# A change to a kernel

A Trainium2 kernel in raw Bass. Each change is traced through the code before it is run; then its result is given, and at the end why.

## The inputs

From the reference program:

~~~python
D_MODEL = 1024
BATCH = 1
SEQ = 256
DEPTH = 2
CTX_LEN = 256
GRID_W = 64
MIX_WIDTH = D_MODEL
A_WIDTH = MIX_WIDTH // 2
A_GROUPS = 4
A_GROUP_CH = A_WIDTH // A_GROUPS
A_CHUNK = 128
NA_HEADS = 8
NA_HEAD_DIM = (MIX_WIDTH - A_WIDTH) // NA_HEADS
NA_WIDTH = NA_HEADS * NA_HEAD_DIM
NA_WIN_ROWS = 8
NA_WIN_COLS = 16
O_NA_Q = 2 * A_WIDTH
O_NA_K = O_NA_Q + NA_WIDTH
O_NA_V = O_NA_K + NA_WIDTH
AB_IN_WIDTH = O_NA_V + NA_WIDTH
FN_WIDTH = MIX_WIDTH // 2
FN_GROUPS = 4
FN_GROUP_CH = FN_WIDTH // FN_GROUPS
GLA_HEADS = 4
GLA_VAL_WIDTH = MIX_WIDTH - FN_WIDTH
GLA_KEY_WIDTH = GLA_VAL_WIDTH // 2
GLA_DK = GLA_KEY_WIDTH // GLA_HEADS
GLA_DV = GLA_VAL_WIDTH // GLA_HEADS
GLA_LOW_RANK = 16
GLA_GATE_TEMP = 16.0
GLA_CHUNK = 64
O_Q = FN_WIDTH
O_K = O_Q + GLA_KEY_WIDTH
O_V = O_K + GLA_KEY_WIDTH
O_G = O_V + GLA_VAL_WIDTH
O_A = O_G + GLA_VAL_WIDTH
CD_IN_WIDTH = O_A + 2 * GLA_LOW_RANK
FFN_HIDDEN = -(-8 * D_MODEL // (3 * 256)) * 256
ROPE_BASE = 10000.0
RMS_EPS = 1e-6
def setup_inputs(seed=0):
    out = dict(first_inputs(seed))
    for name, value in second_inputs(seed + 1).items():
        if name != "x":
            out[name + "_2"] = value
    return out
def setup_inputs(seed=0):
    import zlib
    import numpy as np
    out = dict(_drawn_inputs(seed))
    spreads = {}
    factors = {'ab_sgu_norm_w': 4.17,
     'ab_sgu_b': 4.471,
     'ab_rel_bias': 4.228,
     'cd_decay_b_fwd': 5.575,
     'cd_decay_b_bwd': 6.329,
     'cd_head_norm_w': 4.107,
     'ev_ckv_gain_2': 6.802,
     'ev_sinks_2': 52.553,
     'od_pe_k_2': 37.632,
     'od_pe_v_2': 4.453}
    for name, (base, spread) in spreads.items():
        noise = np.random.default_rng([zlib.crc32(name.encode()), seed]).standard_normal(out[name].shape)
        drawn = base * np.exp(spread * noise) if base else spread * noise
        out[name] = jnp.asarray(drawn.astype(out[name].dtype))
    for name, factor in factors.items():
        out[name] = (out[name] * factor).astype(out[name].dtype)
    return out
~~~

## The kernel

This version passes the check below. Parts that the changes do not touch are left out, as marked.

~~~python
from contextlib import ExitStack
import itertools
import math
import numpy as np
import concourse.bass as bass
from concourse import mybir
F32 = mybir.dt.float32
U32 = mybir.dt.uint32
F32R = mybir.dt.float32r
BF16 = mybir.dt.bfloat16
ALU = mybir.AluOpType
ACT = mybir.ActivationFunctionType
AX_X = mybir.AxisListType.X
P = 128
D = 1024
DC = D // P
SEQ = 256
CTX = 256
TT = SEQ + CTX
FFN = 2816
FC = FFN // P
# ... lines 22 to 24 left out
LARGE = 3e38
# ... lines 26 to 28 left out
TILES = 16
SLOT = TILES * P
RING = 6
BANKS = 8
# ... lines 33 to 53 left out
SLOTS_ADA = 16 * DC // TILES
# ... lines 55 to 63 left out
SLOTS_FFN = FC * 3 * DC // TILES
SLOTS_MOE = EXPERTS * (FE // P) * 3 * DC // TILES
SLOTS_EXPERT = SLOTS_MOE // EXPERTS
FFN_AT = [SLOTS_ADA + 10 + 4]
# ... lines 68 to 74 left out
    def up(self, name, n=1):
        self.count[name] = self.count.get(name, 0) + n
        v = self.count[name]
        return v + self.i * self.per[name] if self.i is not None and name in self.per else v
    def enter(self, i, per):
        self.i, self.per, self.before = i, per, dict(self.count)
# ... lines 81 to 86 left out
def build(nc, stream, ada_stream, c_rows, small, x_t, ctx_t, mem_t, ab_bias, sgu, t5_bias, band_bias, cmp_bias, out):
    with ExitStack() as ctx:
        def sb(name, cols, dt=F32):
            return ctx.enter_context(nc.sbuf_tensor(name, [P, cols], dt))
        sems = {}
        def sem(name):
            if name not in sems:
                sems[name] = ctx.enter_context(nc.semaphore(name))
            return sems[name]
        with ExitStack() as plain:
            ring, hs, arena = (plain.enter_context(nc.sbuf_tensor(name, [P, cols], F32)) for name, cols in (
# ... lines 98 to 100 left out
        ring_part, hs_part = sb("ring_part", RING * SLOT, F32R), sb("h_part", DC * TT, F32R)
# ... lines 102 to 113 left out
        filler = sb("filler", SEQ, BF16)
        PS = [ctx.enter_context(nc.psum_tensor(f"bank{i}", [P, 512], F32)) for i in range(BANKS)]
        xv = xs[:, :].rearrange("p (c t) -> p c t", c=DC)
        hv = hs[:, :].rearrange("p (c t) -> p c t", c=DC)
        h_part = hs_part[:, :].rearrange("p (c t) -> p c t", c=DC)
        modv = mod[:, :].rearrange("p (l n s) -> p l n s", l=2, n=48)
        scalev = mod_scale[:, :].rearrange("p (l m c s) -> p l m c s", l=2, m=2, c=DC)
        def small_at(name, pattern=None, **dims):
            a, w = COL[name]
            v = consts[:, a:a + w]
            return v.rearrange(pattern, **dims) if pattern else v
        ident, ones = small_at("ident"), small_at("ones")
        neg_sinks = neg_sink[:, :].rearrange("p (g i) -> p g i", g=2)
        def area(at, cols, pattern=None, **dims):
            assert at + cols <= ARENA, (at, cols)
            v = arena[:, at:at + cols]
            return v.rearrange(pattern, **dims) if pattern else v
        def part_area(at, cols, pattern=None, **dims):
            v = arena_part[:, at:at + cols]
            return v.rearrange(pattern, **dims) if pattern else v
# ... lines 134 to 140 left out
        cmpv = area(CMPB, 512, "p (q h n) -> p q h n", q=2, h=16)
# ... lines 142 to 148 stand in the diff
        ada_row = area(4096, 2048)
# ... lines 150 to 177 left out
        slot_high = [part_area(13312 + SLOT * i, SLOT) for i in range(2)]
        next_high = part_area(10240, DC * SEQ, "p (c t) -> p c t", c=DC)
        cd_high = part_area(6144, DC * TT, "p (c t) -> p c t", c=DC)
        lowrank_high, lowrank_low = (part_area(12288 + 256 * i, 256, "p (c n) -> p c n", c=DC) for i in range(2))
        def next_slot_high(j, slots, at=8192):
            first = FFN_AT[j] + SLOTS_FFN
            highs = {first + 1 + i: slot_high[(first + i) % 2] for i in range(slots - 1)}
            return highs | {first: part_area(at, SLOT)}
# ... lines 186 to 194 stand in the diff
        g_silu = area(2560, 1024, "p (h t) -> p h t", h=4)
# ... lines 196 to 198 left out
        states = area(8192, 2048, "p (d c n e) -> p d c n e", d=2, c=2, n=4)
        qe = area(10240, 1024, "p (d c t) -> p d c t", d=2, c=2)
# ... lines 201 to 228 left out
        q_oT = area(0, 2048, "p (c t) -> p c t", c=8)
        kcT, vcT, ksT, kwT = (area(2048 + 256 * i, 256) for i in range(4))
# ... lines 231 to 240 stand in the diff
                      hv[:, 4:8, SEQ:TT].rearrange("p (t j) e -> p t j e", t=2)]
        x_tok_high = part_area(0, 2048, "p (t e) -> p t e", t=2)
        x_tok_low = part_area(2048, 2048, "p (t e) -> p t e", t=2)
# ... lines 244 to 275 left out
        X2 = slice(0, SEQ)
# ... lines 277 to 283 left out
        def full(b):
            return sem(f"bank_full{b}")
        def free(b):
            return sem(f"bank_free{b}")
# ... lines 288 to 301 left out
            def next_bank(self):
                b = self.round % BANKS
                self.round += 1
                return self.fill(b)
# ... lines 306 to 322 left out
            def emptied(self):
                return self._nth(self.turn - 1)
            def filled(self):
                return self._nth(self.turn - 1) + 1
            def freed(self, turn):
                return free(self._turn(turn)[0]), self._nth(turn) + 1
            def all_freed(self, first, n):
                return [self.freed(t) for t in range(max(first, first + n - BANKS), first + n)]
# ... lines 331 to 378 left out
        def products(book, w, n_out, rhs, cols, kc=DC, ready=None, after=None):
# ... lines 380 to 406 left out
        def token_steps(book, w, lhs, tiles, n=2, cols=512):
# ... lines 408 to 420 left out
        def keep_busy(book, n, cols=SEQ):
# ... lines 422 to 437 left out
        def sum_pe(book, name, at, cols, chunks=DC):
# ... lines 439 to 456 left out
        def rstd_pe(book, cols, busy=0):
# ... lines 458 to 460 left out
        def root_act(book, cols, eps_at, n=D):
# ... lines 462 to 477 left out
        def squares_act(book, cols, ready, sq=None):
# ... lines 479 to 513 left out
        def residual_dve(book, l, m, sides, between=None):
# ... lines 515 to 575 left out
        def norm_act(book, n, highs=None, sq=None, before=None):
# ... lines 577 to 613 left out
                        .then_inc(sem("ln_ready"), 1)
# ... lines 615 to 623 left out
                        .then_inc(sem("ln_ready"), 1)
            return shift_stream
        def norm_dve(book, n, evict, ahead, add, between=None, highs=None):
# ... lines 627 to 641 left out
                ahead(c, guess).then_inc(sem("begun"), 1)
# ... lines 643 to 654 left out
            book.eng.wait_ge(sem("begun"), begun)
# ... lines 656 to 707 left out
        def ln_pe(book, ready, at=X2):
# ... lines 709 to 721 left out
        def ln_act(book, n, at=X2):
# ... lines 723 to 741 left out
        def ln_residual_dve(book, between=None):
# ... lines 743 to 754 left out
        def split_slot(book, n, i, used=None, per=RING, highs=None, cols=SLOT):
            if used is not None:
                book.eng.wait_ge(sem("slots_used"), used if i is None else used + i * per)
            landed = 16 * (n // RING + 1)
            book.eng.wait_ge(sem(f"slot_landed{n % RING}"), landed if i is None else landed + i * (16 * per // RING))
            at = slice(n % RING * SLOT, n % RING * SLOT + cols)
            high = (highs[n] if highs else slot_high[n % 2])[:, 0:cols]
            round_dve(book, high, ring[:, at])
            low_dve(ring_part[:, at], ring[:, at], high).then_inc(sem("slot_split"), 1)
        def slot_high_act(book, n, highs, fresh=False, used=None):
            if not fresh:
                book.eng.wait_ge(sem("slots_used"), n if used is None else used)
            book.eng.wait_ge(sem(f"slot_landed{n % RING}"), 16 * (n // RING + 1))
            nc.scalar.activation(highs[n], ring[:, n % RING * SLOT:(n % RING + 1) * SLOT], ACT.Copy)\
                .then_inc(sem("slot_rounded"), 1)
        def slot_low_dve(book, n, highs):
            at = slice(n % RING * SLOT, (n % RING + 1) * SLOT)
            book.eng.wait_ge(sem("slot_rounded"), book.up("slot_rounded"))
            low_dve(ring_part[:, at], ring[:, at], highs[n]).then_inc(sem("slot_split"), 1)
        def next_slots_act(book, j, highs, back=DC + 1):
# ... lines 775 to 787 left out
        def half_low_dve(book, n, highs, part):
            cols = SLOT // 2
            if part == 0:
                book.eng.wait_ge(sem("slot_rounded"), book.up("slot_rounded"))
            at = slice(n % RING * SLOT + part * cols, n % RING * SLOT + (part + 1) * cols)
            ins = low_dve(ring_part[:, at], ring[:, at], highs[n][:, part * cols:(part + 1) * cols])
            if part:
                ins.then_inc(sem("slot_split"), 1)
        def mixed_act(book, high):
            book.eng.wait_ge(*book.freed(book.turn - 1))
            for c in range(DC):
                nc.scalar.activation(high[:, c, :], hv[:, c, X2], ACT.Copy).then_inc(sem("mixed_high"), 1)
        def mixed_low_dve(book, high, n, highs):
            for c in range(DC):
                book.eng.wait_ge(sem("mixed_high"), book.up("mixed_high"))
                low_dve(h_part[:, c, X2], hv[:, c, X2], high[:, c, :]).then_inc(sem("mixed_split"), 1)
            split_slot(book, n + 2, None, highs=highs)
            def between(c):
                if c == 3:
                    split_slot(book, n + 3, None, used=n + 3, highs=highs)
            return between
        def rms_split_act(book, l, m, sides, ready, sq=None):
# ... lines 810 to 820 left out
        def rms_split_dve(book, l, m, sides, high=None, spread=None):
# ... lines 822 to 841 left out
        def ln_act_split(book, n, high=None):
# ... lines 843 to 846 left out
            nc.scalar.activation(mean[:, :], PS[b][:, 0:SEQ // 4], ACT.Identity, scale=1.0 / D).then_inc(free(b), 1)
# ... lines 848 to 866 left out
                        .then_inc(sem("ln_ready"), 1)
            return shift_stream
        def ln_dve(book, n, split=False, at=X2, high=None, gap=None):
# ... lines 870 to 895 left out
        def split_product(book, w, out_ap, high, low, start, stop, tile=None, highs=None):
            first = w.t % TILES == 0 if tile is None else tile == 0
            if first:
                book.eng.wait_ge(sem("slot_split"), book.up("slot_split"))
# ... lines 900 to 908 left out
        def split_products(book, w, n_out, high, low, cols, highs, ready="in_split", after=None):
            pair = []
            for n in range(2):
                pair.append(book.next_bank())
                book.eng.wait_ge(free(pair[-1]), book.emptied())
            for k in range(DC):
                book.eng.wait_ge(sem(ready), book.up(ready))
                for n, b in enumerate(pair):
                    m = split_product(book, w, PS[b][:, 0:cols], high[:, k, 0:cols], low[:, k, 0:cols],
                                      k == 0, k == DC - 1, tile=n * DC + k, highs=highs)
                    if k == DC - 1:
                        m.then_inc(full(b), 1)
            w.t += TILES
            if after:
                for n in range(2):
                    after(n, book.turn - 2 + n)
            more_split_products(book, w, n_out - 2, high, low, cols, highs, after)
        def more_split_products(book, w, n_out, high, low, cols, highs, after=None):
            for n in range(n_out):
                b = book.next_bank()
                book.eng.wait_ge(free(b), book.emptied())
                for k in range(DC):
                    m = split_product(book, w, PS[b][:, 0:cols], high[:, k, 0:cols], low[:, k, 0:cols],
                                      k == 0, k == DC - 1, highs=highs)
                m.then_inc(full(b), 1)
                if after:
                    after(n + 2, book.turn - 1)
        def split_token_products(book, w, high, low, tiles, highs, n=2, cols=512):
# ... lines 937 to 944 left out
                    book.eng.wait_ge(sem("slot_split"), book.up("slot_split"))
# ... lines 946 to 958 left out
        def ffn_block_pe(book, w, low, cols, nf, first_use=False, after=None):
# ... lines 960 to 1005 left out
        def ffn_block_act(book, cols, nf, down_turns=DC):
# ... lines 1007 to 1014 left out
        def ffn_block_dve(book, cols, nf, n, i, ahead, between=None, final=None, chunks=DC):
# ... lines 1016 to 1046 left out
        def ffn_pe(book, w, low, cols, after=None):
# ... lines 1048 to 1056 left out
        def ffn_act(book, cols, before_rest=None, rest_turns=DC):
# ... lines 1058 to 1064 left out
        def ffn_begin_dve(book, j, cols, more=None, clear=True, at=(1, 4)):
# ... lines 1066 to 1073 left out
        def ffn_dve(book, j, cols, keep, final=None, in_loop=None, in_rest=None):
# ... lines 1075 to 1094 left out
        def score_bank(n):
            return n % 4
# ... lines 1097 to 1100 left out
        def score_at(n, cols, skip=0):
            at = AT + STEP // 2 * (n % 6) + skip
            return area(at, cols)
# ... lines 1104 to 1145 left out
        def attention_act(book, steps):
            for what, a in order(len(steps)):
# ... lines 1148 to 1180 left out
                elif st["outs"]:
                    b = book.fill(out_bank(a))
                    book.eng.wait_ge(full(b), book.filled())
                    if st["late"]:
                        for dst, out, factor in st["outs"]:
                            nc.scalar.activation(dst, factor, ACT.Copy).then_inc(sem("out_factor"), 1)
# ... lines 1187 to 1190 left out
        def attention_dve(book, steps):
# ... lines 1192 to 1199 left out
                book.eng.wait_ge(sem("dve_step"), book.up("dve_step"))
            def scale(a):
# ... lines 1202 to 1211 left out
                    nc.vector.tensor_reduce(total, segs, AX_X, ALU.add).then_inc(sem("dve_step"), 1)
# ... lines 1213 to 1216 left out
                nc.vector.reciprocal(r, total).then_inc(sem("dve_step"), 1)
                step_done()
                if st["gate"] is not None:
                    gate = st["gate"]
                    rg = r if len(gate.shape) == 2 else r.rearrange("p (u n) -> p u n", u=gate.shape[1])
                    nc.vector.tensor_tensor(rg, rg, gate, ALU.mult).then_inc(sem("dve_step"), 1)
# ... lines 1223 to 1226 left out
            for what, a in order(len(steps)):
                st = steps[a]
# ... lines 1229 to 1235 stand in the diff
                    taken = []
                    for u, unit in enumerate(units):
                        b = book.fill(score_bank(unit["n"]))
# ... lines 1239 to 1262 left out
                            ins.then_inc(sem("dve_step"), 1)
                            step_done()
                            nc.vector.tensor_scalar(least, least, st["scale"], None, ALU.mult)\
# ... lines 1266 to 1276 left out
                            ins.then_inc(sem("dve_step"), 1)
# ... lines 1278 to 1304 left out
        def step(a, units, n, seg, scale, outs, extra=0, gate=None, mask=None, sink=None, joint=False, keep=None,
                 halves=True, copy_dve=False, late=None):
            whole_seg = score_at(units[0]["n"], n * (seg + extra)).rearrange("p (n k) -> p n k", n=n)
            sink_at = whole_seg[:, :, seg:seg + 1] if sink is not None else None
            used = whole_seg[:, :, 0:seg + 1] if sink is not None else whole_seg[:, :, 0:seg]
            direct = units[0]["direct"] is not None
            return dict(units=units, n=n, segs=used, scale=scale, outs=outs, gate=gate, mask=mask,
                        sink=sink, sink_at=sink_at, joint=joint, keep=keep, halves=halves, copy_dve=copy_dve, late=late,
                        direct=direct, fused=not (direct or joint or mask is not None))
        def unit(n, scores, turns, values, fills=(), direct=None):
            return dict(n=n, scores=scores, turns=turns, values=values, fills=fills, direct=direct)
        def segments(buf, n):
            return buf.rearrange("p (n k) -> p n k", n=n)
        def columns(buf, n):
            return [buf[:, P * j:P * (j + 1)] for j in range(n)]
        def bank_at(b, n, k):
            return PS[b][:, 0:n * k].rearrange("p (n k) -> p n k", n=n)
        def half(h):
            return slice(64 * h, 64 * h + 64)
# ... lines 1324 to 1383 left out
        def band_steps():
            steps = []
            for t, first in ((1, 0), (1, 2), (0, 0)):
# ... lines 1387 to 1389 left out
                for g in range(2):
                    n = 2 * a + g
                    b, r = score_bank(n), half(g)
                    buf = segments(score_at(2 * a, heads * (seg + 1), g * heads * (seg + 1)), heads)
                    units.append(unit(
# ... lines 1395 to 1399 left out
                        fills=[(buf[:, i, 0:seg], bank_at(b, heads, seg)[:, i, :],
# ... lines 1401 to 1408 left out
        def cross_steps(layer):
            xk, xvv = mem_keys[layer], mem_values[layer]
            steps = []
            for h in range(4):
                b, o = score_bank(h), out_bank(h)
                one = unit(
# ... lines 1415 to 1419 left out
                steps.append(step(h, [one], 2, SEQ, 128 ** -0.5, [(hv[:, h, X2], PS[o][:, X2])], copy_dve=True))
            return steps
# ... lines 1422 to 1440 stand in the diff
                    a, units = len(steps), []
                    o, nk = out_bank(a), P * (t + 1)
                    for g in range(2):
# ... lines 1444 to 1446 left out
                        buf = segments(flat, 2 * heads)
                        values, fills = [], []
                        for i in range(heads):
# ... lines 1450 to 1456 stand in the diff
                                       for m in range(2) for k in range(t + 1)]
                            fills += [(buf[:, 2 * i + m, :], bank_at(b, 2 * heads, nk)[:, 2 * i + m, :],
# ... lines 1459 to 1463 left out
                    gate = gates[:, t, :].rearrange("p (g i n) -> p g i n", g=2, n=3)[:, :, i0:i0 + heads, 1:3]
                    gate = gate.rearrange("p g i n -> p g (i n)") if heads == 1 else gate
# ... lines 1466 to 1468 left out
        marks = {}
        @block.tensor
        def _(pe):
# ... lines 1472 to 1488 left out
# ... lines 1489 to 1494 stand in the diff
# ... lines 1495 to 1522 left out
            for n in range(TILES):
                columns, rows = PS[b][:, 2 * n:2 * n + 2], ada_row[0:2, n * P:(n + 1) * P]
# ... lines 1525 to 1655 left out
            values = mem_value_products()
# ... lines 1657 to 1666 left out
            for h in range(4):
# ... lines 1668 to 1672 left out
                                             attT[:, d, h, t, :], start=d == 0, stop=d == 1)
# ... lines 1674 to 1688 stand in the diff
                turns.append((b, bk.emptied()))
            (sums, sums_free), *spreads = turns[:3]
            begun = turns[3:]
            tiles = [w.tiles(TILES)[0] for _ in range(2)]
# ... lines 1693 to 1745 left out
            def small_token_products(name, n):
                b = bk.next_bank()
                pe.wait_ge(free(b), bk.emptied())
                sw = small_at(name, "p (c n) -> p c n", c=DC)
                for t in range(2):
                    for k in range(DC):
                        m = nc.tensor.matmul(PS[b][:, t * n:(t + 1) * n], xv[:, k, t * P:(t + 1) * P], sw[:, k, :],
                                             start=k == 0, stop=k == DC - 1)
                m.then_inc(full(b), 1)
# ... lines 1755 to 1798 left out
            def cross(n):
                keep_busy(bk, 1)
                products(bk, w, 4, x_x, SEQ, ready=lambda k: pe.wait_ge(sem("ln_ready"), bk.up("ln_ready")))
# ... lines 1802 to 1806 left out
            bk.up("ln_ready", 8)
            keep_busy(bk, 2)
# ... lines 1809 to 1818 stand in the diff
                b = bk.next_bank()
                pe.wait_ge(free(b), bk.emptied())
                for q in range(32):
                    s, jj, r = q // TILES, q % TILES, 32 * (q % 4)
                    m = nc.tensor.matmul(PS[b][r:r + 32, 0:P], blk[:, kv, q, :], parts[s][:, jj * P:(jj + 1) * P],
                                         start=q < 4, stop=q >= 28)
# ... lines 1825 to 1837 stand in the diff
            for g in range(2):
                m = nc.tensor.matmul(PS[b][half(g), 0:15], small_at("w2_k"), hid[0][:, g, 0:15], start=True, stop=True)
# ... lines 1840 to 1842 left out
            for j in range(4):
                for g in range(2):
# ... lines 1845 to 1850 stand in the diff
            normed(lambda after: split_products(bk, w, DC, od_mixed, h_part, SEQ, od_out_high, ready="mixed_split",
# ... lines 1852 to 1854 left out
            pair = []
            for t in range(2):
# ... lines 1857 to 1863 stand in the diff
                                         start=k == 0, stop=k == DC - 1)
                    if k == DC - 1:
                        m.then_inc(full(b), 1)
            for t in range(2):
                for hc in range(2):
                    b = bk.next_bank()
                    pe.wait_ge(free(b), bk.emptied())
                    for c in range(4):
# ... lines 1872 to 1877 stand in the diff
            nc.tensor.matmul(PS[b][:, 0:8], small_at("earlier"), e_one[:, 0, :], start=True, stop=True)
            nc.tensor.matmul(PS[b][:, 8:16], ones, e_one[:, 0, :], start=True, stop=False)
# ... lines 1880 to 1885 stand in the diff
# ... lines 1886 to 2030 left out
        def _(act):
            bk = Book(act)
            def to(dst, func=ACT.Copy, rows=slice(0, P), cols=TT, scale=1.0):
                b = bk.next_bank()
                act.wait_ge(full(b), bk.filled())
                nc.scalar.activation(dst, PS[b][rows, 0:cols], func, scale=scale).then_inc(free(b), 1)
# ... lines 2037 to 2195 left out
            for c in range(DC):
# ... lines 2197 to 2200 left out
                nc.scalar.activation(next_high[:, c, :], xv[:, c, X2], ACT.Copy).then_inc(sem("in_high"), 1)
# ... lines 2202 to 2229 left out
            def split_high(n, i=None):
# ... lines 2231 to 2234 left out
                nc.scalar.activation(high, ring[:, where], ACT.Copy).then_inc(sem("moe_high"), 1)
# ... lines 2236 to 2243 left out
            bk.up("in_split", 6 * DC)
# ... lines 2245 to 2259 stand in the diff
            cross(4)
# ... lines 2261 to 2267 left out
            def gathered():
                for n, b in enumerate(GATHER_BANKS):
                    bk.fill(b)
                    act.wait_ge(full(b), bk.filled())
                    dst = (x_e_high if n < 4 else x_e_low)[:, 2 * (n % 4):2 * (n % 4) + 2, :]
# ... lines 2273 to 2287 left out
            with nc.scalar.Fori(0, times) as i:
# ... lines 2289 to 2302 left out
                def down_high(e, n):
                    b = bk.fill(4 + n)
                    act.wait_ge(full(b), bk.filled())
                    nc.scalar.activation(acc_high[:, n * 512:(n + 1) * 512], PS[b][:, :], ACT.Copy,
                                         scale=slot_gate[:, e:e + 1]).then_inc(sem("acc_high"), 1)
# ... lines 2308 to 2332 left out
        def _(dve):
            bk = Book(dve)
            def to(dst, rows=slice(0, P), cols=TT):
                b = bk.next_bank()
                dve.wait_ge(full(b), bk.filled())
                nc.vector.tensor_copy(dst, PS[b][rows, 0:cols]).then_inc(free(b), 1)
# ... lines 2339 to 2347 left out
                nc.vector.tensor_tensor(values, values, biases, ALU.add).then_inc(sem("dve_step"), 1)
                dve.wait_ge(sem("dve_step"), bk.up("dve_step"))
# ... lines 2350 to 2390 left out
            nc.vector.reciprocal(stats[:, 20:24], stats[:, 20:24]).then_inc(sem("dve_step"), 1)
            dve.wait_ge(sem("dve_step"), bk.up("dve_step"))
# ... lines 2393 to 2533 left out
                    nc.vector.scalar_tensor_tensor(z, z, 0.0, soft[:, d, c, :], ALU.min, ALU.subtract).then_inc(sem("dve_step"), 1)
                    dve.wait_ge(sem("dve_step"), bk.up("dve_step"))
# ... lines 2536 to 2555 left out
                dve.wait_ge(sem("dve_step"), bk.up("dve_step"))
                nc.vector.tensor_tensor(x, x, rope_tmp[:, c, :], ALU.add).then_inc(sem("dve_step"), 1)
                dve.wait_ge(sem("dve_step"), bk.up("dve_step"))
# ... lines 2559 to 2604 left out
                                ins.then_inc(sem("dve_step"), 1)
                                dve.wait_ge(sem("dve_step"), bk.up("dve_step"))
# ... lines 2607 to 2623 left out
                        ins.then_inc(sem("dve_step"), 1)
                        dve.wait_ge(sem("dve_step"), bk.up("dve_step"))
# ... lines 2626 to 2689 left out
                    nc.vector.max(top8[:, t, :], src).then_inc(sem("dve_step"), 1)
                    dve.wait_ge(sem("dve_step"), bk.up("dve_step"))
                    nc.vector.match_replace(wk, top8[:, t, :], src, -3e38).then_inc(sem("dve_step"), 1)
                    dve.wait_ge(sem("dve_step"), bk.up("dve_step"))
                nc.vector.tensor_tensor(wk, wk, s, ALU.is_equal).then_inc(sem("dve_step"), 1)
                dve.wait_ge(sem("dve_step"), bk.up("dve_step"))
                nc.vector.tensor_scalar(wk, wk, NEG, None, ALU.mult).then_inc(sem("dve_step"), 1)
# ... lines 2697 to 2707 left out
            between = mixed_low_dve(bk, ev_mixed, EV_OUT, ev_out_high)
# ... lines 2709 to 2717 left out
            def keep_x(c):
                if c == 0:
                    dve.wait_ge(sem("ln_ready"), 2 * DC)
# ... lines 2721 to 2724 left out
            def level_x(c, guess):
                return nc.vector.tensor_tensor(xv[:, c, X2], xv[:, c, X2], PS[guess][:, X2], ALU.subtract)
# ... lines 2727 to 2750 stand in the diff
                    win = bass.AP(part.tensor, part.offset, [list(part.ap[0]), [1, 32], [16, 15]])
                    emb = small_at(pe_name)[half(g), :].rearrange("p (q z) -> p q z", z=1)
# ... lines 2753 to 2779 stand in the diff
            def split_low(n):
                dve.wait_ge(sem("moe_high"), bk.up("moe_high"))
                where, high = moe_slot(n)
                low_dve(ring_part[:, where], ring[:, where], high).then_inc(sem("moe_split"), 1)
# ... lines 2784 to 2812 left out
            def x_low(n):
                b = bk.order[x_first + n][0]
                dve.wait_ge(sem("x_tok_high"), bk.up("x_tok_high"))
                t, cols = n // 2, slice(n % 2 * 512, (n % 2 + 1) * 512)
                nc.vector.tensor_tensor(x_tok_low[:, t, cols], PS[b][:, :], x_tok_high[:, t, cols].bitcast(F32),
                                        ALU.subtract).then_inc(free(b), 1)
# ... lines 2819 to 2834 left out
            x_low(1)
            dve.wait_ge(sem("chosen"), bk.up("chosen", 2))
# ... lines 2837 to 2842 stand in the diff
                for t in range(2):
# ... lines 2844 to 2852 left out
            nc.vector.tensor_scalar(whole[:, 0:1], passes_f[:, 1:2], float(EXPERTS), None, ALU.add)\
# ... lines 2854 to 2860 stand in the diff
            nc.vector.tensor_scalar(w1, e, 1.0, None, ALU.add).then_inc(sem("dve_step"), 1)
# ... lines 2862 to 2878 left out
            dve.wait_ge(sem("ln_ready"), 5 * DC)
# ... lines 2880 to 2946 left out
        def _(pool):
            pool.dma_start(consts[:, 0:N_EARLY], small[:, 0:N_EARLY]).then_inc(sem("small_landed"), 16)
            nc.gpsimd.memset(filler[:, :], 1.0).then_inc(sem("filler_set"), 1)
# ... lines 2950 to 2972 left out
            pool.wait_ge(sem("in_split"), marks["cd_normed"])
# ... lines 2974 to 2979 left out
            for t in range(2):
                pool.wait_ge(sem("score_added"), 8 * (t + 1))
                nc.gpsimd.affine_select(out=idx_score[:, t, :], in_=idx_score[:, t, :], compare_op=ALU.is_ge,
                                        fill=NEG, base=t * P, pattern=[[-1, SEQ]], channel_multiplier=1)\
# ... lines 2984 to 2994 stand in the diff
# ... lines 2995 to 3024 left out
            sp.wait_ge(sem("ln_ready"), LN_EVENTS)
            sp.dma_start(out.rearrange("p (c t) -> p c t", c=DC), xv[:, :, SEQ:TT]).then_inc(sem("out_stored"), 16)
            sp.wait_ge(sem("out_stored"), 16)
def _by_column(w):
    k, n = w.shape
    return w.reshape(k // P, P, n // P, P).transpose(2, 0, 1, 3).reshape(-1, P, P)
def _by_row(w):
    k, n = w.shape
    return w.reshape(k // P, P, n // P, P).transpose(0, 2, 1, 3).reshape(-1, P, P)
# ... lines 3034 to 3053 left out
def _paired(n, apart):
    return np.concatenate([np.arange(64) + 64 * h for i in range(apart) for h in (i, i + apart)])[:n]
# ... lines 3056 to 3126 left out
def _layout(i):
# ... lines 3128 to 3132 left out
    tiles = [_by_row(i["ada_w"][0][:, 0:2048]), _by_column(w[:, 0:512]), _by_row(w[:, 512:1024]),
# ... lines 3134 to 3149 left out
    def cross(l):
        return [_by_column(i["xa_w_q_2"][l]), _by_column(i["xa_w_o_2"][l])]
# ... lines 3152 to 3163 stand in the diff
        tiles += _moe_tiles(i["moe_w_gate_2"][0, e], i["moe_w_up_2"][0, e], i["moe_w_down_2"][0, e])
# ... lines 3165 to 3185 left out
    def turned(x):
# ... lines 3187 to 3204 left out
~~~

## The check

Each version is built for the chip and then run in the instruction-level simulator with its race detector on. The run must end, and the outputs must be finite and agree with the reference within bounds. A version can fail by a data race, a semaphore race, a deadlock, NaN or inf, wrong values, a read of memory that it has not written, or a refusal by the build. The simulator fills memory that was never written with NaN and refuses most reads of bytes that still belong to an earlier tile.

## Change 1, to the kernel above

~~~diff
--- before.py
+++ after.py
@@ -142,7 +142,7 @@
         STEP = 1032
         AT = T5 - 3 * STEP - 2048 - 1024 - 144
         pt_buf = [area(AT + 3 * STEP + 512 * i, 512) for i in range(4)]
-        pt_cmp = [[area(AT + 3 * STEP + 2048 + 512 * t + 256 * u, 256) for u in range(2)] for t in range(2)]
+        pt_cmp = [area(AT + 3 * STEP + 2048 + 512 * t, 512) for t in range(2)]
         att_stats = area(AT + 3 * STEP + 3072, 144, "p (i k n) -> p i k n", i=3, k=3)
         sqv = area(0, DC * TT, "p (c t) -> p c t", c=DC)
         sq_ev = area(15360, DC * SEQ, "p (c t) -> p c t", c=DC)
@@ -186,9 +186,12 @@
         cd_slot_high = next_slot_high(0, 8, 10240)
         EV_OUT, OD_OUT = FFN_AT[2] - 8, FFN_AT[2] + SLOTS_FFN + 11
         ev_out_high = {EV_OUT + n: part_area(at, SLOT) for n, at in enumerate((0, 4352, 13312, 0))}
-        od_out_high = {OD_OUT + n: part_area(at, SLOT) for n, at in enumerate((8192, 10240, 15360, 8192))}
+        od_out_high = {OD_OUT + n: part_area(at, SLOT) for n, at in enumerate((8192, 6144, 15360, 8192))}
         ev_mixed, od_mixed = (part_area(at, DC * SEQ, "p (c t) -> p c t", c=DC) for at in (6400, 13312))
-        ev_slot_high, od_slot_high = next_slot_high(1, 8), next_slot_high(2, 7)
+        ev_slot_high = next_slot_high(1, 8)
+        OD_AT = FFN_AT[2] + SLOTS_FFN
+        od_slot_high = {OD_AT: part_area(8192, SLOT)}
+        od_slot_high |= {OD_AT + n: slot_high[(OD_AT + i) % 2] for i, n in enumerate((1, 2, 7, 8, 9, 10))}
         fT = area(0, 1024, "p (g t) -> p g t", g=4)
         q_ro = area(1024, 512, "p (c t) -> p c t", c=2)
         k_ro = area(1536, 1024, "p (c t) -> p c t", c=2)
@@ -231,10 +234,10 @@
         vs_vw = area(3072, 512, "p (t e) -> p t e", t=2)
         blk = area(3584, 2048, "p (v q n) -> p v q n", v=2, q=32)
         hid = [area(5632 + 32 * i, 32, "p (g n) -> p g n", g=2) for i in range(2)]
-        kcmpT = area(5696, 16)
-        v_cmp = area(6208, 512, "p (j g e) -> p j g e", j=4, g=2)
+        kcmpT = area(5696, 32)
+        v_cmp = area(3584, 512, "p (j g e) -> p j g e", j=4, g=2)
         gates = area(5856, 96, "p (t e) -> p t e", t=2)
-        quarters = [area(5952 + P * i, P) for i in range(2)]
+        quarters = [area(4096 + 1024 * i, P) for i in range(2)]
         xq = area(0, 1024, "p (c t) -> p c t", c=4)
         mem_keys = [area(10272, 1024, "p (c t) -> p c t", c=4), hv[:, 0:4, SEQ:TT]]
         mem_values = [area(11296, 1024, "p (t e) -> p t e", t=2).rearrange("p t (j e) -> p t j e", j=2),
@@ -1229,7 +1232,7 @@
                 units, segs, n = st["units"], st["segs"], st["n"]
                 if what == "S":
                     for unit in units:
-                        if unit["n"] >= 6:
+                        if unit["n"] - 6 in turned:
                             b, nth = book.order[turned[unit["n"] - 6]]
                             book.eng.wait_ge(full(b), nth + 1)
                     least = att_stats[:, a % 3, 0, 0:n]
@@ -1422,19 +1425,18 @@
         def nsa_steps():
             steps = []
             for t in range(2):
-                a, units = len(steps), []
-                for g in range(2):
-                    n = 2 * a + g
-                    b, r = score_bank(n), half(g)
-                    buf = score_at(2 * a, 256, 256 * g)
-                    units.append(unit(
-                        n, [(PS[b][:, 16 * i:16 * i + 15], q_oT[r, i, t * P:(t + 1) * P], kcmpT[r, 0:15])
-                            for i in range(8)],
-                        columns(buf, 2), [],
-                        fills=[(segments(buf, 8)[:, :, 0:15], bank_at(b, 8, 16)[:, :, 0:15],
-                                cmpv[:, t, 8 * g:8 * g + 8, 0:15])]))
+                a = len(steps)
+                n, buf = 2 * a, score_at(2 * a, 512)
+                b = score_bank(n)
+                by_group = buf.rearrange("p (g i k) -> p g i k", g=2, i=8)[:, :, :, 0:15]
+                from_bank = PS[b][:, 0:256].rearrange("p (i g k) -> p g i k", g=2, i=8)[:, :, :, 0:15]
+                one = unit(
+                    n, [(PS[b][:, 32 * i:32 * i + 32], q_oT[:, i, t * P:(t + 1) * P], kcmpT[:, :]) for i in range(8)],
+                    columns(buf, 4), [],
+                    fills=[(by_group, from_bank,
+                            cmpv[:, t, :, :].rearrange("p (g i) n -> p g i n", g=2)[:, :, :, 0:15])])
                 gate = gates[:, t, :].rearrange("p (h n) -> p h n", n=3)[:, :, 0]
-                steps.append(step(a, units, 16, 15, 1.0, [], extra=17, gate=gate, joint=True, keep=pt_cmp[t]))
+                steps.append(step(a, [one], 16, 15, 1.0, [], extra=17, gate=gate, joint=True, keep=[pt_cmp[t]]))
             keys = area(2048 + 512, 512, "p (n k) -> p n k", n=2)
             for t, heads in ((1, 1), (0, 2)):
                 for i0 in range(0, 8, heads):
@@ -1450,7 +1452,7 @@
                             h = i0 + i
                             to = PS[o][r, i * P:(i + 1) * P]
                             j, blk_at = h % 4, h // 4
-                            values.append((to, v_cmp[:, j, g, :], pt_cmp[t][g][:, blk_at * P:(blk_at + 1) * P],
+                            values.append((to, v_cmp[:, j, g, :], pt_cmp[t][:, (2 * g + blk_at) * P:(2 * g + blk_at + 1) * P],
                                            True, False))
                             values += [(to, vs_vw[:, k, P * m + g * 64:P * m + (g + 1) * 64],
                                         probs(n, (2 * i + m) * (t + 1) + k), False, m == 1 and k == t)
@@ -1489,6 +1491,10 @@
             def warm(n):
                 for _ in range(n):
                     nc.tensor.matmul(PS[BANKS - 1][:, X2], filler[:, 0:P], filler[:, :], start=True, stop=True)
+            def warm_spare(b, n):
+                pe.wait_ge(free(b), bk.filled_in[b])
+                for _ in range(n):
+                    nc.tensor.matmul(PS[b][:, X2], filler[:, 0:P], filler[:, :], start=True, stop=True)
             pe.wait_ge(sem("filler_set"), 1)
             warm(70)
             pe.wait_ge(sem("small_landed"), 16)
@@ -1674,15 +1680,18 @@
                 m.then_inc(full(b), 1)
             for taken in states_done:
                 pe.wait_ge(*taken)
-            for h in range(4):
-                b = bk.next_bank()
-                pe.wait_ge(free(b), bk.emptied())
-                r, c = half(h % 2), h // 2
+            for c in range(2):
+                pair = []
+                for _ in range(2):
+                    pair.append(bk.next_bank())
+                    pe.wait_ge(free(pair[-1]), bk.emptied())
                 for n in range(4):
                     for d in range(2):
-                        m = nc.tensor.matmul(PS[b][:, n * 64:(n + 1) * 64], states[r, d, c, n, :],
-                                             qe[r, d, c, n * 64:(n + 1) * 64], start=d == 0, stop=d == 1)
-                m.then_inc(full(b), 1)
+                        for hh, b in enumerate(pair):
+                            m = nc.tensor.matmul(PS[b][:, n * 64:(n + 1) * 64], states[half(hh), d, c, n, :],
+                                                 qe[half(hh), d, c, n * 64:(n + 1) * 64], start=d == 0, stop=d == 1)
+                            if n == 3 and d == 1:
+                                m.then_inc(full(b), 1)
             turns = []
             for _ in range(3 + 4):
                 b = bk.next_bank()
@@ -1809,10 +1818,8 @@
             normed(lambda after: ffn_pe(bk, w, h_part, SEQ, after))
             marks["od_split"] = bk.count["slot_split"]
             keep_busy(bk, 1)
-            split_products(bk, w, 12, next_high, h_part, SEQ, od_slot_high)
-            split_token_products(bk, w, next_high, h_part, 2, od_slot_high, n=1, cols=2 * P)
-            pe.wait_ge(sem("ln_ready"), bk.up("ln_ready", DC))
-            small_token_products("w_gates", 48)
+            split_products(bk, w, 6, next_high, h_part, SEQ, od_slot_high)
+            quarters_taken = []
             for kv in range(2):
                 pe.wait_ge(sem("windows_ready"), bk.up("windows_ready"))
                 parts = w.slots(2)
@@ -1825,13 +1832,18 @@
                     if jj == 0:
                         m.then_inc(sem("slots_used"), 1)
                 m.then_inc(full(b), 1)
+                quarters_taken.append(bk.freed(bk.turn - 1))
+            more_split_products(bk, w, 2, next_high, h_part, SEQ, od_slot_high)
+            hidden_taken = []
             for kv in range(2):
-                pe.wait_ge(*bk.freed(bk.turn - 2))
+                pe.wait_ge(*quarters_taken[kv])
                 b = bk.next_bank()
                 pe.wait_ge(free(b), bk.emptied())
                 nc.tensor.matmul(PS[b][:, 0:32], quarters[kv], small_at("fold"), start=True, stop=True)\
                     .then_inc(full(b), 1)
-            for taken in bk.all_freed(bk.turn - 2, 2):
+                hidden_taken.append(bk.freed(bk.turn - 1))
+            more_split_products(bk, w, 2, next_high, h_part, SEQ, od_slot_high)
+            for taken in hidden_taken:
                 pe.wait_ge(*taken)
             b = bk.next_bank()
             pe.wait_ge(free(b), bk.emptied())
@@ -1845,6 +1857,10 @@
                     m = nc.tensor.matmul(PS[b][32 * j:32 * j + 15, g * 64:(g + 1) * 64], hid[1][:, g, 0:15],
                                          small_at("w2_v"), start=True, stop=True)
             m.then_inc(full(b), 1)
+            pe.wait_ge(sem("ln_ready"), bk.up("ln_ready", DC))
+            small_token_products("w_gates", 48)
+            more_split_products(bk, w, 2, next_high, h_part, SEQ, od_slot_high)
+            split_token_products(bk, w, next_high, h_part, 2, od_slot_high, n=1, cols=2 * P)
             for taken in bk.all_freed(bk.turn - 8, 8):
                 pe.wait_ge(*taken)
             attention_pe(bk, nsa_steps())
@@ -1857,7 +1873,9 @@
                 pair.append(bk.next_bank())
                 pe.wait_ge(free(pair[-1]), bk.emptied())
             router = small_at("w_router", "p (c n) -> p c n", c=DC)
+            spare = bk.round % BANKS
             for k in range(DC):
+                warm_spare(spare, 4)
                 pe.wait_ge(sem("ln_ready"), bk.up("ln_ready"))
                 for t, b in enumerate(pair):
                     m = nc.tensor.matmul(PS[b][:, 0:EXPERTS], xv[:, k, t * P:(t + 1) * P], router[:, k, :],
@@ -1872,6 +1890,8 @@
                         m = nc.tensor.transpose(PS[b][:, c * P:(c + 1) * P], xv[:, 4 * hc + c, t * P:(t + 1) * P],
                                                 ident)
                     m.then_inc(full(b), 1)
+            spare = (bk.round + 1) % BANKS
+            warm_spare(spare, 6)
             pe.wait_ge(sem("chosen"), bk.up("chosen", 2))
             b = bk.next_bank()
             pe.wait_ge(free(b), bk.emptied())
@@ -1880,6 +1900,7 @@
             nc.tensor.matmul(PS[b][:, 8:16], small_at("earlier"), e_one[:, 1, :], start=False, stop=True)
             nc.tensor.matmul(PS[b][:, 16:24], ones, e_one[:, 0, :], start=True, stop=False)
             nc.tensor.matmul(PS[b][:, 16:24], ones, e_one[:, 1, :], start=False, stop=True).then_inc(full(b), 1)
+            warm_spare(spare, 20)
             low_done = bk.all_freed(bk.turn - 5, 4)
             x_turns = []
             def gather():
@@ -2245,15 +2266,22 @@
             shift_stream = cross(1)
             ffn_act(bk, SEQ, shift_stream, rest_turns=0)
             norm_act(bk, 2, next_high, before=lambda: next_slots_act(bk, 2, od_slot_high, 5))()
-            for c in range(8):
+            bk.turn += 2
+            for c in range(4):
                 to(q_oT[:, c, :], cols=SEQ, scale=64 ** -0.5)
-            bk.turn += 4 + 2
-            to(gates[:, :, :].rearrange("p t e -> p (t e)"), ACT.Sigmoid, cols=96)
             for kv in range(2):
                 to(quarters[kv], cols=P)
+            for c in range(4, 6):
+                to(q_oT[:, c, :], cols=SEQ, scale=64 ** -0.5)
             for kv in range(2):
                 to(hid[kv].rearrange("p g n -> p (g n)"), ACT.Gelu_apprx_tanh, cols=32)
+            for c in range(6, 8):
+                to(q_oT[:, c, :], cols=SEQ, scale=64 ** -0.5)
             bk.turn += 2
+            to(gates[:, :, :].rearrange("p t e -> p (t e)"), ACT.Sigmoid, cols=96)
+            for n in range(2):
+                slot_high_act(bk, OD_OUT + n, od_out_high, fresh=True)
+            bk.turn += 2 + 2
             attention_act(bk, nsa_steps())
             mixed_act(bk, od_mixed)
             norm_act(bk, 3)
@@ -2727,24 +2755,17 @@
             ffn_dve(bk, 2, SEQ, keep_x)
             marks["od_rounded"] = bk.up("slot_rounded", 2) - 1
             norm_dve(bk, 2, final_x, level_x, final_x, None, next_high)
-            def split_od(n):
-                at = FFN_AT[2] + SLOTS_FFN + n
-                if n == 2:
+            def split_od(n, begun=None):
+                if begun is None:
                     dve.wait_ge(sem("slot_split"), marks["od_split"] + 2)
-                split_slot(bk, at, None, used=at if n > 2 else None, highs=od_slot_high)
+                split_slot(bk, OD_AT + n, None, used=None if begun is None else OD_AT + begun + 1, highs=od_slot_high)
             split_od(2)
-            nc.vector.memset(v_cmp[:, :, :, :], 0.0)
             nc.vector.memset(score_at(0, 512), 0.0)
             nc.vector.memset(blk[:, :, :, :], 0.0).then_inc(sem("blk_cleared"), 1)
-            bk.turn += 8
-            for n in range(3, 6):
-                split_od(n)
-            to(kcT, cols=SEQ)
-            split_od(6)
-            for dst in (vcT, ksT, kwT):
+            for dst in (kcT, vcT):
                 to(dst, cols=SEQ)
             for kv, (src, pe_name) in enumerate(((kcT, "pe_k"), (vcT, "pe_v"))):
-                dve.wait_ge(*bk.freed(bk.turn - 4 + kv))
+                dve.wait_ge(*bk.freed(bk.turn - 2 + kv))
                 dve.wait_ge(sem("blk_cleared"), 1)
                 for g in range(2):
                     part = src[half(g), :]
@@ -2753,27 +2774,40 @@
                     m = nc.vector.tensor_tensor(blk[half(g), kv, :, 16 * g:16 * g + 15], win,
                                                 emb.broadcast_to([64, 32, 15]), ALU.add)
                 m.then_inc(sem("windows_ready"), 1)
-            for t in range(2):
-                to(vs_vw[:, t, :], cols=2 * P)
-            dve.wait_ge(*bk.freed(bk.turn))
-            bk.turn += 1
-            nc.vector.memset(score_at(2, 512), 0.0)
-            for t in range(2):
-                g0 = gates[:, t, 0:48:3]
-                nc.vector.tensor_scalar(g0, g0, small_at("cmp_row_ok")[:, t:t + 1], None, ALU.mult).then_inc(sem("dve_step"), 1)
-                dve.wait_ge(sem("dve_step"), bk.up("dve_step"))
-            split_slot(bk, OD_OUT, None, highs=od_out_high)
-            bk.turn += 4
+            split_od(7, begun=2)
+            split_od(8, begun=3)
+            bk.turn += 4 + 2
+            dve.wait_ge(*bk.freed(bk.turn - 2))
+            nc.vector.memset(kcmpT, 0.0)
+            nc.vector.memset(v_cmp[:, :, :, :], 0.0).then_inc(sem("dve_step"), 1)
+            dve.wait_ge(sem("dve_step"), bk.up("dve_step"))
+            bk.turn += 2 + 2 + 2
+            split_od(9, begun=8)
             b = bk.next_bank()
             dve.wait_ge(full(b), bk.filled())
-            nc.vector.tensor_copy(kcmpT[:, 0:15], PS[b][:, 0:15]).then_inc(free(b), 1)
+            for g in range(2):
+                ins = nc.vector.tensor_copy(kcmpT[half(g), 16 * g:16 * g + 15], PS[b][half(g), 0:15])
+            ins.then_inc(free(b), 1)
             b = bk.next_bank()
             dve.wait_ge(full(b), bk.filled())
             for j in range(4):
                 rows = slice(32 * j, 32 * j + 15)
                 ins = nc.vector.tensor_copy(v_cmp[rows, j, :, :].rearrange("p g e -> p (g e)"), PS[b][rows, 0:P])
             ins.then_inc(free(b), 1)
-            split_slot(bk, OD_OUT + 1, None, highs=od_out_high)
+            split_od(10, begun=9)
+            dve.wait_ge(*bk.freed(bk.turn))
+            bk.turn += 1
+            for t in range(2):
+                g0 = gates[:, t, 0:48:3]
+                nc.vector.tensor_scalar(g0, g0, small_at("cmp_row_ok")[:, t:t + 1], None, ALU.mult).then_inc(sem("dve_step"), 1)
+                dve.wait_ge(sem("dve_step"), bk.up("dve_step"))
+            for dst in (ksT, kwT):
+                to(dst, cols=SEQ)
+            bk.up("slot_rounded", 2)
+            for t in range(2):
+                to(vs_vw[:, t, :], cols=2 * P)
+            nc.vector.memset(score_at(2, 512), 0.0).then_inc(sem("dve_step"), 1)
+            dve.wait_ge(sem("dve_step"), bk.up("dve_step"))
             attention_dve(bk, nsa_steps())
             between = mixed_low_dve(bk, od_mixed, OD_OUT, od_out_high)
             norm_dve(bk, 3, *mixed_ops(), between)
@@ -2837,6 +2871,7 @@
             for ps in range(PASSES):
                 ins = nc.vector.tensor_copy(e_in[:, :, 8 * ps:8 * ps + 8], e_one[:, :, :])
             ins.then_inc(sem("dve_step"), 1)
+            x_low(2)
             b = bk.next_bank()
             dve.wait_ge(full(b), bk.filled())
             for ps in range(PASSES):
@@ -2854,7 +2889,6 @@
                 .then_inc(sem("passes_known"), 1)
             choose(slice(0, 2), (0, 1))
             pick_tokens()
-            x_low(2)
             x_low(3)
             dve.wait_ge(sem("top_exp"), bk.up("top_exp"))
             e, w1, w2 = (stats[:, 34 + 2 * n:36 + 2 * n] for n in range(3))
@@ -2984,11 +3018,14 @@
                     .then_inc(sem("score_masked"), 1)
             pool.wait_ge(*marks["cross_taken"])
             nc.gpsimd.memset(down_acc[:, :, X2], 0.0).then_inc(sem("acc_cleared"), 1)
-            for k in range(2):
-                n = FFN_AT[2] + SLOTS_FFN + k
+            for k in range(4):
+                n = OD_AT + k if k < 2 else OD_OUT + k - 2
                 at = slice(n % RING * SLOT, (n % RING + 1) * SLOT)
+                if k == 2:
+                    pool.wait_ge(sem("slot_split"), marks["od_split"] + 7)
                 pool.wait_ge(sem("slot_rounded"), marks["od_rounded"] + k)
-                nc.gpsimd.tensor_tensor(ring_part[:, at], ring[:, at], od_slot_high[n].bitcast(F32), ALU.subtract)\
+                high = (od_slot_high if k < 2 else od_out_high)[n]
+                nc.gpsimd.tensor_tensor(ring_part[:, at], ring[:, at], high.bitcast(F32), ALU.subtract)\
                     .then_inc(sem("slot_split"), 1)
         @block.sync
         def _(sp):
@@ -3152,12 +3189,13 @@
     tiles += cross(0)
     tiles += _ffn_tiles(i["ff_w_gate_2"][0], i["ff_w_up_2"][0], i["ff_w_down_2"][0])
     w = i["od_w_in_2"][0]
-    tiles.append(_by_column(np.concatenate(
-        [w[:, 0:1024][:, _paired(1024, 8)], w[:, 1024:1280], w[:, 1280:1408], w[:, 1536:1664]], 1)))
-    tiles.append(_by_row(np.concatenate([w[:, 1408:1536], w[:, 1664:1792]], 1)))
+    q = w[:, 0:1024][:, _paired(1024, 8)]
+    tiles.append(_by_column(np.concatenate([w[:, 1024:1280], q[:, 0:512]], 1)))
     for n in ("od_w1_k_2", "od_w1_v_2"):
         w1 = i[n][0].reshape(32, 64, P)
         tiles.append(np.concatenate([w1, w1], 1))
+    tiles.append(_by_column(np.concatenate([q[:, 512:1024], w[:, 1280:1408], w[:, 1536:1664]], 1)))
+    tiles.append(_by_row(np.concatenate([w[:, 1408:1536], w[:, 1664:1792]], 1)))
     tiles.append(_by_column(i["od_w_out_2"][0][_paired(1024, 8)]))
     tiles += cross(1)
     for e in range(EXPERTS):
~~~

### Trace

1. The hunks in order.
- `pt_cmp[t]` becomes one 512-column buffer.
- `od_out_high[1]` moves from 10240 to 6144. `od_slot_high` is remade for slots 0, 1, 2, 7, 8, 9, 10.
- `kcmpT` grows to 32 columns. `v_cmp` moves to 3584, and `quarters` to 4096 and 5120.
- `attention_dve` tests `unit["n"] - 6 in turned`.
- `nsa_steps` merges two group units into one and re-indexes the values.
- `warm_spare` is new. The GLA state products are interleaved over two banks.
- The PE od projections are reordered. Warm matmuls are added around the router and `chosen`.
- ACT evictions are reordered, and ACT now rounds OD_OUT+0 and +1.
- DVE is reordered and loses its splits of OD_OUT+0 and +1. `x_low(2)` moves earlier.
- Pool now makes the low parts of OD_OUT+0 and +1. The weight order changes.

2. Do weights match products? The first concatenation has 256 + 512 columns: 48 tiles, slots 0 to 2, giving kc, vc, q0..q3. `w1_k` and `w1_v` have 32 tiles each, slots 3, 4 and 5, 6. Next come q4..q7, ks, kw in slots 7 to 9, then the row-ordered 16 tiles in slot 10. PE runs 6 outputs, two window products, 2 outputs, two folds, 2 outputs, later 2 outputs, then the token products. These agree, and OD_OUT stays at OD_AT+11.

3. Do the three books agree on turns? With T as PE's first turn: kc, vc T, T+1; q0..3 T+2..5; windows T+6, 7; q4, 5 T+8, 9; folds T+10, 11; q6, 7 T+12, 13; `kcmpT` T+14; `v_cmp` T+15; gates T+16; ks, kw T+17, 18; tokens T+19, 20.
ACT: `+= 2`, four q, two quarters, two q, two hid, two q, `+= 2`, gates, `+= 4` gives 21. DVE: two copies, `+= 6`, `+= 6` gives 14; then two copies, one skip, two and two give 21. All agree.

4. Moved buffers. `v_cmp` 3584..4096 lies over `blk` kv 0, q 0..15. The memset follows `dve.wait_ge(*bk.freed(bk.turn - 2))` with turn T+8, so it waits for T+6, which ACT frees only after all 32 kv 0 matmuls. `quarters[0]` at 4096 covers kv 0, q 16..19, written by ACT after `full` of T+6; `quarters[1]` at 5120 covers kv 1, written after T+7. The sets do not meet. `kcmpT` ends at 5728, below gates at 5856, and starts where `hid` ends. The `dve_step` wait orders both memsets before the copies.

5. Split waits. In the w1 loop `slots_used` is raised at `jj == 0`, so a count of OD_AT+b+1 means slot b has begun and, matmuls completing in order, b-1 is done. Slot 7 shares its high buffer with 1 (`begun=2`), 8 with 2 (`begun=3`), 9 with 7 (`begun=8`), 10 with 8 (`begun=9`). Each frees the right buffer. Does any block? Slot 8 begins before `kcmpT` is needed, and slot 9 begins after DVE has emptied T+14 and T+15; DVE issues `split_od(10, begun=9)` after both copies. No cycle.

6. NSA merge. `kcmpT` is block-diagonal: group g fills rows `half(g)`, columns 16g..16g+14, and the rest is zeroed. One 32-column product per i therefore gives both groups, and `"p (i g k) -> p g i k"` with k=16 reads them. The 512-column buffer with stride 32 puts g, i at 256g+32i; `columns(buf, 4)` transposes into index `2 * g + blk_at`. Units n are 0 and 2, and the membership test handles the missing 1 and 3. Some lines of the attention functions are left out.

7. GLA: h = 2c+hh keeps the bank order; paired matmuls with different row halves write different banks, which avoids the row-tile collision. Each accumulation keeps its start and stop inside its own bank and columns.

8. `warm_spare` waits for `free(b)` and issues on PE only. Whole groups begin later with `start=True` after it in queue order. `filled_in` is defined, if at all, in left-out lines. `x_low(2)` moves over DVE work; it waits only on `x_tok_high`, whose ACT producers are left out.

9. High buffers for OD_OUT. ACT writes 8192 and 6144 after the gates eviction at T+16; OD_AT's high at 8192 was read by T+1. Nothing printed for this phase still holds 6144..8192, since the old `v_cmp` at 6208 has moved.

10. The `slot_split` counter, with S = `marks["od_split"]`. Pool raises S+1 and S+2 for slots 0 and 1. DVE waits `marks["od_split"] + 2` before slot 2 (S+3), then 7, 8, 9, 10 raise S+4..S+7. Pool waits `marks["od_split"] + 7`, then raises S+8 and S+9 for OD_OUT+0 and +1. Those handovers are closed.

11. What follows on DVE? `attention_dve`, then `mixed_low_dve(bk, od_mixed, OD_OUT, od_out_high)`. Its body waits `mixed_high` eight times, then calls `split_slot(book, n + 2, None, highs=highs)`. With `used` None the only wait, apart from the one on DVE's own rounding, is `slot_landed`, after which `low_dve(...).then_inc(sem("slot_split"), 1)`. Nothing there waits for S+9. Before the change DVE itself split OD_OUT and OD_OUT+1, so its own queue ordered the count; those two calls are gone, and `bk.up("slot_rounded", 2)` only counts.

12. Could another chain order Pool before DVE? `mixed_high` comes from ACT, which waits for a freed attention bank; attention rests on PE, ACT and DVE. ACT's OD_OUT rounding precedes Pool's work and does not follow it. `slot_landed` for OD_OUT+2 (OD_AT+13) depends on reuse of ring position OD_AT+7, not on Pool. PE's first wait for S+8 is in the od_out `split_products`, after attention, and DVE does not wait for that before raising its increment. No printed line joins them.

13. Consequence: if Pool lags, DVE's increment for OD_OUT+2 can be S+8, and PE's wait for OD_OUT+0 passes with that slot's low part unwritten. Two engines raise the counter unordered, and PE's S+8 wait can be met by either. Engines are independent processors, synchronised only through semaphores, as the Trainium skill's architecture page states; Pool's likely early finish is no order.

14. Weighing: placements, turns, weights and the merge hold. The unordered Pool and DVE increments of `slot_split` stand on every schedule as a missing edge, though normal timing would give right values. A stale ring read would be the data consequence of the same fault. The forecast is a semaphore race on `slot_split`, at PE's wait for OD_OUT.

Verdict before the run: it fails with a semaphore race (chance of passing: 24 in 100).

### Result

The version failed with a semaphore race.

~~~text
SemaphoreRace: DVE (I-20309) increments semaphore 122:slot_split from 142 to 143 and is not ordered after PE (I-7802)'s wait for it >= 141, which can be met by Pool (I-22995) (incremented it to 141) and also by this update: on hardware the wait may pass after either.
~~~

## Trying a fix

Steps 11 to 13 found this fault. PE I-7802's wait for 141 is S+8, which Pool I-22995 makes, so S is 133 and Pool ends at 142. DVE I-20309's 142 to 143 is the `OD_OUT + 2` split. DVE needs an edge from Pool's S+9, placed before `mixed_low_dve`.

~~~diff
--- before.py
+++ after.py
@@ -2810,4 +2810,5 @@
             dve.wait_ge(sem("dve_step"), bk.up("dve_step"))
             attention_dve(bk, nsa_steps())
+            dve.wait_ge(sem("slot_split"), marks["od_split"] + 9)
             between = mixed_low_dve(bk, od_mixed, OD_OUT, od_out_high)
             norm_dve(bk, 3, *mixed_ops(), between)
~~~

The wait for 142 puts DVE's increment to 143 after both Pool increments, including the one to 141 that PE's wait counts, so it no longer races. Pool needs only the earlier S+7 and ACT's rounding before attention, so no cycle is visible. A wrong count would deadlock, but 133 + 9 matches the message. The main risk is a second fault hidden behind this one, in left-out attention lines, `warm_spare` or the moved buffers. Chance of passing: 78 in 100.

The patched version passed the check.

The pass confirms that this edge removes the reported race and hid no second fault that the check sees; the patched version was not run on a chip. It cures the fault and keeps Pool's share. It gives up overlap of DVE's eight `h_part` low parts with Pool's work; waiting just before `split_slot` would keep it. "A wrong count would deadlock" is too broad: one too low would leave an increment unordered.

## Why change 1 failed

The rule is that an update which can meet a wait must be ordered after that wait, or after the increments which the wait counted. It comes from what the race detector reported and from how a wait for at least a count works. In the earlier kernel DVE split all four OD_OUT slots itself, so its own program order gave the count.

The Trainium skill's architecture page says that engines synchronise only through semaphores. On a chip, a lagging Pool would let PE multiply a stale low part (not run); the race is real, though likely rare.

The trace in hindsight. Steps 11 to 13 decided it, and the runs bear them out.

Step 5 is false where it says "slot 9 begins after DVE has emptied T+14 and T+15". PE needs no such free: gates at T+16 and ks, kw at T+17 and T+18 reuse the banks of T+8, T+9 and T+10, which ACT frees. `split_od(9, begun=8)` also precedes both copies. Its conclusion of no cycle still stands.

Steps 6 and 8 rested partly on left-out lines (the attention functions, `filled_in`, the producers of `x_tok_high`). The patched version leaves those places unchanged and passes, which settles these doubts for the check.

To carry over. When part of a run of increments on one counting semaphore moves to another engine, check that the old engine's next increment is ordered after the moved ones, or after the waits that count them; its own program order no longer supplies the count.
